# A change to a kernel

A Trainium2 kernel in raw Bass. Each change is traced through the code before it is run; then its result is given, and at the end why.

## The inputs

From the reference program:

~~~python
D_MODEL = 1024
BATCH = 1
SEQ = 256
DEPTH = 1
GRID_W = 64
CTX_LEN = 256
N_HEADS = 6
QK_NOPE_DIM = 128
QK_ROPE_DIM = 64
V_HEAD_DIM = 128
Q_LORA_RANK = 384
KV_LORA_RANK = 256
MLA_WIDTH = N_HEADS * V_HEAD_DIM
FOURIER_GROUPS = 4
FOURIER_GROUP_DIM = 64
FOURIER_WIDTH = FOURIER_GROUPS * FOURIER_GROUP_DIM
MIX_WIDTH = MLA_WIDTH + FOURIER_WIDTH
IN_PROJ_WIDTH = FOURIER_WIDTH + Q_LORA_RANK + KV_LORA_RANK + QK_ROPE_DIM
ROPE_BASE = 10000.0
Q_BLOCK = 128
N_EXPERTS = 32
TOP_K = 4
D_FF = 1024
SWIGLU_LIMIT = 7.0
SWIGLU_ALPHA = 1.702
EXPERT_BLOCK = 128
RMS_EPS = 1e-6
N_MOD = 6
DEPTH_2 = 2
HEAD_DIM = 64
MOBA_HEADS = D_MODEL // (2 * HEAD_DIM)
MOBA_BLOCK = 256
MOBA_TOPK = 3
NSA_HEADS = D_MODEL // (2 * HEAD_DIM)
NSA_KV_GROUPS = 2
NSA_HEADS_PER_GROUP = NSA_HEADS // NSA_KV_GROUPS
NSA_CMP_BLOCK = 32
NSA_CMP_STRIDE = 16
NSA_CMP_HIDDEN = 256
NSA_SLC_BLOCK = 64
NSA_TOPN = 16
NSA_WINDOW = 512
NSA_FORCE_SCORE = 1e6
FOX_HEADS = D_MODEL // HEAD_DIM
NEG_INF = -1e30
def setup_inputs(seed=0):
    out = dict(first_inputs(seed))
    for name, value in second_inputs(seed + 1).items():
        if name != "x":
            out[name + "_2"] = value
    return out
def setup_inputs(seed=0):
    import zlib
    import numpy as np
    out = dict(_drawn_inputs(seed))
    spreads = {}
    factors = {'norm_ffn_post': 3.228,
     'norm_q_lat': 7.241,
     'norm_kv_lat': 2.799,
     'b_router': 2.773,
     'b_gate': 8.0,
     'b_up': 8.0,
     'b_down': 8.0,
     'mix_norm_2': 5.627,
     'cmp_pos_k_2': 8.0,
     'final_norm_2': 2.869}
    for name, (base, spread) in spreads.items():
        noise = np.random.default_rng([zlib.crc32(name.encode()), seed]).standard_normal(out[name].shape)
        drawn = base * np.exp(spread * noise) if base else spread * noise
        out[name] = __import__('jax').numpy.asarray(drawn.astype(out[name].dtype))
    for name, factor in factors.items():
        out[name] = (out[name] * factor).astype(out[name].dtype)
    return out
~~~

## The kernel

This version passes the check below. Parts that the changes do not touch are left out, as marked.

~~~python
import math
from contextlib import ExitStack
import numpy as np
import concourse.bass as bass
import concourse.mybir as mybir
F32 = mybir.dt.float32
I32 = mybir.dt.int32
U32 = mybir.dt.uint32
ALU = mybir.AluOpType
ACT = mybir.ActivationFunctionType
AX = mybir.AxisListType.X
P = 128
D = 1024
C = D // P
SEQ = 256
QT = SEQ // P
NEG = -1e30
HEADS = 6
NOPE, ROPE, VDIM = 128, 64, 128
QLAT, KVLAT = 384, 256
FOUR = 256
IN_W = FOUR + QLAT + KVLAT + ROPE
EPS = 1e-6
EXPERTS, TOPK, FF = 32, 4, 1024
SLOTS = 64
SPARE = (SEQ * TOPK) // (SLOTS + 1)
PASSES = EXPERTS + SPARE + 1
LIMIT, ALPHA = 7.0, 1.702
PARTS = 10
PLACE = (1, 2, 9, 3, 4, 5, 6, 7, 8, 0)
TURN_EXPERTS = 5
PAD = 16
MARK = 2.0 * SEQ
HD = 64
EVEN_IN = 2840
MQ, MK, MV, NQ, KC, VC, KSL, VSL, KWN, VWN, GZ = 0, 512, 1024, 1536, 2048, 2176, 2304, 2432, 2560, 2688, 2816
ODD_IN = 3088
# ... lines 38 to 43 stand in the diff
_at = 0
for _name, _n in (("pre", 8), ("mix", 16), ("mlp", 16), ("qlat", 3), ("kvlat", 2), ("c", 8), ("cctx", 8), ("bmod", 16),
                  ("post", 8), ("ffn", 8), ("fpost", 8)):
    ROWS[_name] = (_at, _n)
    _at += _n
NROWS = _at
CONST = {}
_at = 0
for _name, _n in (("ident", P), ("ones", P), ("tri", QT * SEQ), ("iota", P), ("causal", QT * SEQ), ("cmpvalid", QT), ("etri", EXPERTS), ("gate16", 16), ("pad", 6),
                  ("twin", HD), ("heads16", 8), ("swap", P), ("ccos", P), ("csin", P), ("rank", QT * SEQ),
                  ("cos", SEQ), ("sin", SEQ), ("ncos", QT * SEQ), ("nsin", QT * SEQ), ("pad_last", 64)):
    CONST[_name] = (_at, _n)
    _at += _n
NCONST = _at
LASTING = CONST["swap"][0]
def shape_constants():
    out = np.zeros((P, NCONST), np.float32)
    buckets = np.zeros((BUCKETS, 2, 512), np.float32)
    def put(name, a):
        a = np.asarray(a, np.float32)
        a = a.reshape(a.shape[0], -1)
        at, n = CONST[name]
        out[:a.shape[0], at:at + n] = a
    eye = np.eye(P)
    put("ident", eye)
    put("ones", np.ones((P, P)))
    swap = np.zeros((P, P))
    for i in range(P // 2):
        swap[2 * i + 1, 2 * i] = -1.0
        swap[2 * i, 2 * i + 1] = 1.0
    put("swap", swap)
    k = np.arange(HD)
    ang = 2 * np.pi * np.outer(k, k) / HD
    put("ccos", np.kron(np.eye(2), np.cos(ang)))
    put("csin", np.kron(np.eye(2), np.sin(ang)))
    n = np.arange(SEQ)
    incl = (n[:, None] <= n[None, :]).astype(np.float32).reshape(QT, P, SEQ).transpose(1, 0, 2)
    ranking = (n[:, None] < n[None, :]).astype(np.float32) + MARK * np.eye(SEQ)
    put("tri", incl)
    put("rank", ranking.reshape(QT, P, SEQ).transpose(1, 0, 2))
    half = ROPE // 2
    inv = (1.0 / (np.float32(10000.0) ** (np.arange(0, half, 2, dtype=np.float32) / np.float32(half)))).astype(np.float32)
    row = (n // 64).astype(np.float32)
    col = (n % 64).astype(np.float32)
    a = np.concatenate([row[:, None] * inv, col[:, None] * inv], axis=-1)
    put("cos", np.tile(np.repeat(np.cos(a).T, 2, axis=0), (2, 1)))
    put("sin", np.tile(np.repeat(np.sin(a).T, 2, axis=0), (2, 1)))
    big = 2 * np.pi * (np.outer(n, n) % SEQ) / SEQ
    norm = 1.0 / math.sqrt(SEQ * HD)
    put("ncos", (np.cos(big) * norm).reshape(QT, P, SEQ).transpose(1, 0, 2))
    put("nsin", (-np.sin(big) * norm).reshape(QT, P, SEQ).transpose(1, 0, 2))
    put("iota", np.tile(np.arange(P), (P, 1)))
    nf = np.maximum(n, 1).astype(np.float32)
    large = 16 + (np.log(nf / np.float32(16)) / np.float32(math.log(64)) * np.float32(16)).astype(np.int32)
# ... lines 98 to 116 left out
def bcast_row(ap, n):
    return bass.AP(ap.tensor, ap.offset, [[0, P], [1, n]])
# ... lines 119 to 141 left out
def cst(m, name, rows=P, lo=0, n=None):
    at, width = CONST[name]
    src = m.consts
    if at >= LASTING:
        src, at = m.early, at - LASTING
    return src[0:rows, at + lo:at + (width if n is None else lo + n)]
# ... lines 148 to 150 left out
def spread(ap, n):
    return ap.rearrange("p (a b) -> p a b", b=1).to_broadcast([ap.shape[0], ap.shape[1], n])
# ... lines 153 to 162 left out
def stage_first(nc, m, t):
# ... lines 164 to 207 left out
    rows = uT.rearrange("p j n -> p (j n)")[:, 0:P]
    mods = rb_kv
    buckets = zone[0:BUCKETS, D:2 * D].rearrange("b (j n) -> b j n", j=2)
    line = m.brows[0:16, 0:512]
# ... lines 212 to 251 left out
    m.toeplitz_out, m.brows_in = m.lasting("toeplitz_out"), m.lasting("brows_in")
# ... lines 253 to 301 left out
    with nc.Block() as block:
# ... lines 303 to 317 left out
        def _(sp):
# ... lines 319 to 348 left out
            for b, name in enumerate(("norm_attn_post", "norm_ffn_pre")):
                for half in range(2):
                    sp.dma_start(gainrow[32 * half:32 * (half + 1), b, :], bass.AP(t[name].tensor, 512 * half, [[0, 32], [1, 512]])).then_inc(
# ... lines 352 to 363 left out
            sp.wait_ge(m.toeplitz_out, 16)
# ... lines 365 to 381 left out
        def _(pe):
# ... lines 383 to 391 left out
            pe.transpose(ps[:, 0, 0:NROWS], rows[0:NROWS, :], ident[0:NROWS, 0:NROWS]).then_inc(rows_t, 1)
# ... lines 393 to 637 left out
            for c in range(C):
                pe.matmul(ps[:, 3, 0:EXPERTS], modc[:, 0, c:c + 1].to_broadcast([P, P]), wr[:, c, :], start=(c == 0), stop=False)
# ... lines 640 to 697 left out
        def _(act):
            early = 2 * P
            act.dma_start(m.consts[:, 0:early], t["consts"][:, 0:early]).then_inc(consts_in, 16)
            for name, src in (("c", t["c"]), ("cctx", t["c_ctx"]), ("bmod", t["b_mod"]), ("pre", t["norm_attn_pre"]),
# ... lines 702 to 705 left out
                act.dma_start(rows[at:at + n, :], bass.AP(src.tensor, 0, [[P, n], [1, P]])).then_inc(rows_in, 16)
# ... lines 707 to 720 left out
            act.copy(silu32[:, :, 0:2], m.silu[:]).then_inc(silu_ready, 1)
            act.wait_ge(mods_ps, 1)
            act.copy(mods[:, 0:SEQ], ps[:, 5, 0:SEQ]).then_inc(mods_sb, 1)
            def modulated(dst, bank, which):
                for c in range(4):
                    act.activation(dst[:, c, :], ps[:, bank + c // 2, (c % 2) * SEQ:(c % 2 + 1) * SEQ], ACT.Identity,
                                   bias=modv[:, c, which:which + 1], scale=gain[:, c, which:which + 1]).then_inc(h_a, 1)
            act.wait_ge(gain_ready, 1)
            act.wait_ge(x_ps, 1)
            modulated(hT, 0, 0)
            act.wait_ge(mods_ps, 2)
            act.copy(mods[:, SEQ:2 * SEQ], ps[:, 0, 0:SEQ]).then_inc(mods_sb, 1)
            act.wait_ge(ctx_in, 16)
            for i in range(QT):
                act.wait_ge(ssum, QT + i)
                act.activation(flat[:, 0:D], ctx_sb[:, i, :], ACT.Square, accum_out=stats[:, 2 + i:3 + i]).then_inc(ssum, 1)
            act.wait_ge(ssum, 4)
            act.activation(stats[:, 6:8], stats[:, 2:4], ACT.Sqrt, scale=1.0 / D, bias=m.eps[:, 0:1]).then_inc(stds, 1)
            def latent(bank, half, dst, sq_dst, w):
                src = ps[:, bank, half * SEQ:(half + 1) * SEQ]
                act.activation(dst, src, ACT.Copy, scale=w)
                return act.activation(sq_dst, src, ACT.Square)
            def kv(bank, half, j, k):
                return latent(bank, half, kvlatT[:, k, j * SEQ:(j + 1) * SEQ], sq_kv[:, k, j * SEQ:(j + 1) * SEQ], col(m, "kvlat", k))
            def q(bank, half, k):
                return latent(bank, half, qlatT[:, k, :], sq_q[:, k, :], col(m, "qlat", k))
            act.wait_ge(gain_ready, 2)
            act.wait_ge(x_ps, 2)
            act.dma_start(buckets, t["buckets"]).then_inc(tab_in, 16)
            modulated(hcT, 0, 1)
            act.wait_ge(proj_ps, 1)
            q(4, 0, 0)
            q(4, 1, 1).then_inc(proj_a, 1)
            act.wait_ge(proj_ps, 2)
            q(5, 0, 2)
            kv(5, 1, 0, 0).then_inc(proj_a, 1)
            act.wait_ge(proj_ps, 3)
            act.wait_ge(proj_v, 1)
            kv(6, 0, 0, 1).then_inc(proj_a, 1)
            act.wait_ge(var_ps, 1)
            act.activation(rb_q, ps[:, 5, 0:SEQ], ACT.Sqrt, scale=1.0 / QLAT, bias=m.eps[:, 0:1]).then_inc(std_ok, 1)
            act.wait_ge(proj_ps, 5)
            kv(4, 0, 1, 0)
            kv(4, 1, 1, 1).then_inc(proj_a, 1)
            act.wait_ge(var_ps, 2)
            act.activation(rb_kv, ps[:, 6, :], ACT.Sqrt, scale=1.0 / KVLAT, bias=m.eps[:, 0:1]).then_inc(std_ok, 1)
            act.wait_ge(var_ps, 3)
            act.activation(stats[:, 8:12], ps[:, 2, 0:4], ACT.Sqrt, scale=1.0 / KVLAT, bias=m.eps[:, 0:1]).then_inc(std_ok, 1)
            act.wait_ge(rope_ps, 1)
            act.wait_ge(proj_ps, 6)
            act.copy(qrope[:, 0:2, :].rearrange("p a n -> p (a n)"), ps[:, 4, :])
            act.copy(qrope[:, 2, :], ps[:, 7, 0:SEQ]).then_inc(rope_sb, 1)
            act.wait_ge(zeroed, 1)
            act.wait_ge(four_ps, 1)
            blocks = ps[:, 5, 0:4 * HD].rearrange("p (a b n) -> p a b n", a=2, b=2)
# ... lines 776 to 783 stand in the diff
                act.activation(val[:, i, :], ps[:, a:a + 2, :].rearrange("p a n -> p (a n)")[:, 0:HEADS * VDIM], ACT.Copy,
                               scale=stats[:, 12 + i:13 + i]).then_inc(val_sb, 1)
            values(0, 0)
            act.wait_ge(four_ps, 2)
            act.copy(vs.rearrange("p a i n -> p (a i n)"), ps[:, 2:4, :].rearrange("p a n -> p (a n)")).then_inc(four_sb, 1)
            values(1, 5)
            act.wait_ge(four_ps, 3)
            act.copy(mixT[:, HEADS:HEADS + 2, :].rearrange("p a n -> p (a n)"), ps[:, 2, :]).then_inc(four_sb, 1)
            values(2, 0)
            values(3, 5)
            def exp(h):
                act.wait_ge(s_neg, h + 1)
                if h >= 2:
                    act.wait_ge(pt_ps, h - 1)
                for i in range(QT):
                    act.activation(prob[:, h % 2, i, :], ps[:, 2 * (h % 2) + i, :], ACT.Exp, bias=top[:, 4 * h + i:4 * h + i + 1],
                                   scale=SCALE, accum_out=top[:, 4 * h + 2 + i:4 * h + 3 + i]).then_inc(s_exp, 1)
            def take(h):
                act.wait_ge(pt_ps, h + 1)
                if h:
                    act.wait_ge(pv_ps, h)
                act.copy(probT[:, 0:2, :].rearrange("p a n -> p (a n)"), ps[:, 4, :]).then_inc(pt_a, 1)
            def store(h):
                act.wait_ge(pv_ps, h + 1)
                act.copy(mixT[:, h, :], ps[:, 4, 0:SEQ]).then_inc(pv_sb, 1)
            exp(0)
            exp(1)
            take(0)
            store(0)
            take(1)
            store(1)
            exp(2)
            exp(3)
            take(2)
            store(2)
            take(3)
            store(3)
            exp(4)
            exp(5)
            take(4)
            store(4)
            take(5)
            act.wait_ge(msum_ps, 1)
            for b in range(2):
                act.copy(mrow[0:64, b, :], ps[0:64, 2 + b, :]).then_inc(msum_sb, 1)
            store(5)
            act.activation(idle, m.eps[:, 0:1], ACT.Sqrt)
            def row(n, bank, dst):
                act.wait_ge(row_ps, n)
                act.copy(dst[:, 0:512], ps[:, bank, :]).then_inc(row_a, 1)
            def mix_power(i):
                for half in range(2):
                    k = 2 * i + half
                    act.wait_ge(mix_ps, k + 1)
# ... lines 838 to 871 left out
            for half in range(2):
                act.copy(m.now[EXPERTS * half:EXPERTS * (half + 1), :], pick[:, 0:1].to_broadcast([EXPERTS, SLOTS])).then_inc(now_sb, 1)
# ... lines 874 to 877 left out
        def _(v):
            v.memset(m.eps[:, 0:1], EPS)
            v.memset(m.eps[:, 1:2], EPS2).then_inc(m.init, 1)
            def normalize(dst, src, j):
# ... lines 882 to 884 left out
                for i in range(QT):
                    v.tensor_scalar(dst[:, i, :], src[:, i, :], stats[:, 4 + 2 * j + i:5 + 2 * j + i], None, ALU.mult).then_inc(normed, 1)
# ... lines 887 to 889 left out
            def modulation(g, bank):
# ... lines 891 to 894 left out
                for b in range(2):
                    raw = ps[:, bank, b * P:(b + 1) * P].rearrange("p (s h t) -> p s h t", s=2, h=2)[:, :, :, 0:2]
                    v.tensor_tensor(parts[:, :, g, :, b, :], raw, bias[:, :, g, :, b, :].to_broadcast([P, 2, 2, 2]), ALU.add).then_inc(modv_ready, 1)
# ... lines 898 to 901 left out
            def modulated(dst, bank, which):
                for c in range(4, C):
                    v.tensor_scalar(dst[:, c, :], ps[:, bank + c // 2, (c % 2) * SEQ:(c % 2 + 1) * SEQ], gain[:, c, which:which + 1],
# ... lines 905 to 947 left out
            v.tensor_tensor(line, ps[0:16, 6, :], buckets[0:16, 1, :], ALU.add).then_inc(line_ready, 1)
            modulate_all(3)
            three = lambda a: a.rearrange("p (b n) -> p b n", b=1).to_broadcast([P, 3, SEQ])
            two = lambda a: a.rearrange("p (b n) -> p b n", b=1).to_broadcast([P, 2, SEQ])
# ... lines 952 to 1036 left out
            def row(n, bank, dst):
                v.wait_ge(row_ps, n)
                v.tensor_copy(dst[:, 512:D], ps[:, bank, :]).then_inc(row_v, 1)
# ... lines 1040 to 1120 left out
            v.tensor_tensor(tmp[:, 0, 0:4], ps[0:EXPERTS, 5, 0:1].to_broadcast([EXPERTS, 4]), limits[:], ALU.is_gt).then_inc(more_ok, 1)
# ... lines 1122 to 1149 left out
def expert_rows(t, e, k):
# ... lines 1151 to 1154 left out
    return w[0, bass.ds(e, 1), k * 512:(k + 1) * 512, :].rearrange("e (p a) n -> p (e a) n", p=P)
def stage_experts(nc, m, t):
# ... lines 1157 to 1175 left out
    def last_before(eng, e):
        at = slice(1 + EXPERTS + e, 2 + EXPERTS + e) if isinstance(e, int) else bass.ds(e + (1 + EXPERTS), 1)
# ... lines 1178 to 1182 left out
    with nc.Block() as block:
# ... lines 1184 to 1225 left out
        def _(pe):
# ... lines 1227 to 1261 left out
            def combine(stop, done):
                for i in range(QT):
                    for half in range(2):
                        rows = slice(SLOTS * half, SLOTS * (half + 1))
                        mm = pe.matmul(ps[:, COMB + 2 * i + half, :], selT[rows, i, :], y[rows, :], start=False, stop=stop,
                                       skip_group_check=True)
                mm.then_inc(done, 1)
# ... lines 1269 to 1312 left out
            with pe.Fori(0, EXPERTS // TURN_EXPERTS) as turn:
                for v in range(TURN_EXPERTS):
                    first = first_pass(pe, bass.ds(turn * TURN_EXPERTS + (1 + v), 1), v)
                    expert(v, turn, first, first_pass(pe, bass.ds(turn * TURN_EXPERTS + (2 + v), 1)))
# ... lines 1317 to 1322 left out
        def _(act):
# ... lines 1324 to 1328 left out
            for half in range(2):
                rest = slice(SLOTS * half + EXPERTS, SLOTS * (half + 1))
                zero = m.consts[rest, CONST["iota"][0]:CONST["iota"][0] + 1].to_broadcast([EXPERTS, 512])
# ... lines 1332 to 1353 left out
        def _(v):
            n = passes(v)
            iota = cst(m, "iota", P, 0, SLOTS)
            twice = iota.rearrange("p (a n) -> p a n", a=1).to_broadcast([P, 2, SLOTS])
            with v.Fori(0, n) as i:
                v.wait_ge(x_ps, i + 1)
                for j in range(QT):
                    ins = v.tensor_scalar(sel[:, j, :], iota, m.keys[:, j, bass.ds(i + 1, 1)], None, ALU.is_equal)
                ins.then_inc(sel_ok, 1)
                v.wait_ge(selt_ps, i)
                for j in range(QT):
                    ins = v.tensor_scalar(selg[:, j, :, :], twice, m.keys[:, j, bass.ds(i, 1)], m.gates[:, j, bass.ds(i, 1)],
# ... lines 1366 to 1368 left out
                v.tensor_copy(now[:], m.pick[:, bass.ds(i + 1, 1)].to_broadcast([2 * EXPERTS, SLOTS])).then_inc(now_ok, 1)
# ... lines 1370 to 1464 left out
class Turnover:
# ... lines 1466 to 1491 left out
    def scale(self, v, k, src, scale, dst, done):
        twice = scale.rearrange("p (a n) -> p a n", a=1).to_broadcast([P, 2, SEQ])
        v.tensor_tensor(dst.rearrange("p (a n) -> p a n", a=2), src.rearrange("p (a n) -> p a n", a=2), twice, ALU.mult).then_inc(self.scaled, 1)
        v.wait_ge(self.scaled, done)
# ... lines 1496 to 1514 left out
def stage_second(nc, m, t):
# ... lines 1516 to 1584 left out
    up_t = [[rows.rearrange("p a n -> p (a n)").rearrange("p (j k n) -> p j k n", j=4, k=4) for rows in two]
# ... lines 1586 to 1609 left out
    wv_in, toe_n_in, toe_m_in, cmp_in, small_in, mv_in, eout_in, oout_in, fox_in, row_in, out_done = (
        m.sem(f"s_{n}") for n in ("wv_in", "toe_n_in", "toe_m_in", "cmp_in", "small_in", "mv_in", "eout_in", "oout_in", "fox_in",
# ... lines 1612 to 1626 left out
    turns = [Turnover(m, n, sems, gain, banks, sq, acc[:]) for n, (gain, banks) in enumerate((
        (("mix", 0), ()), (("mlp", 0), (6, 7, 0, 1)), (("mix", 8), (6, 7, 0, 1)), (("mlp", 8), (2, 3, 4, 5))))]
    up_ps, relu_ok, sqr_ok, var_ps, var_ok, r2_ok, split_ok, couple_ps, product_ps, first_ok, mid_ok, block_ok = (
        m.sem(f"mlp_{n}") for n in ("up_ps", "relu_ok", "sqr_ok", "var_ps", "var_ok", "r2_ok", "split_ok", "couple_ps", "product_ps",
                                    "first_ok", "mid_ok", "block_ok"))
    up_t_ok, up_s_ok, up_first, up_sum = (m.sem(f"mlp_{n}") for n in ("up_t_ok", "up_s_ok", "up_first", "up_sum"))
    xb_ps, xb_ok, fsq, fbias, fstd, finv, fgain, pgain, fdone_p, fdone_a, fdone_v = (
        m.sem(f"fin_{n}") for n in ("xb_ps", "xb_ok", "fsq", "fbias", "fstd", "finv", "fgain", "pgain", "done_p", "done_a", "done_v"))
    UP = (((2, 3, 4, 5), (6, 7, 0, 1)), ((6, 7, 0, 1), (2, 3, 4, 5)))
    UP_AT = {1: (0, 0), 6: (0, SEQ), 2: (1, 0), 7: (1, SEQ), 5: (2, 0), 4: (2, SEQ), 3: (3, 0)}
    W1_TURNS = (3, 3, 2)
    PRODUCTS = ((1, 6, 7, 5, 3, 4, 2), (1, 6, 7, 5, 4, 3, 2))
    BANKS = ((6, 7, 0, 2, 3, 4, 5), (2, 3, 4, 5, 6, 7, 0))
    HI, LO = slice(0, 512), slice(512, D)
    W1 = [stack(t["mlp_w1_2"][layer]) for layer in range(2)]
    W2 = [t["mlp_w2_2"][layer].rearrange("(g h i p) n -> p g i h n", p=P, h=2, i=2) for layer in range(2)]
    def product_bank(layer, n):
        return ps[:, BANKS[layer][PRODUCTS[layer].index(n)], :]
    def quarters(layer, c):
        w = mlp_w2[layer][c % 4]
        return w[:, 0, LO], w[:, 0, HI], w[:, 1, LO], w[:, 1, HI]
    def hidden(c):
        low = 4 * (c // 2) + c % 2
        return hid4[:, low, 0:P], hid4[:, low + 2, 0:P], hid4[:, low, P:SEQ], hid4[:, low + 2, P:SEQ]
    def up_quarters(layer, g):
        w = mlp_w1[layer][g % 3]
        return w[:, 0:4, 0:SEQ], w[:, 0:4, SEQ:], w[:, 4:C, 0:SEQ], w[:, 4:C, SEQ:]
    TOKENS = (hT[:, 0:4, 0:P], hT[:, 4:C, 0:P], hT[:, 0:4, P:SEQ], hT[:, 4:C, P:SEQ])
    def up_place(layer, g, n):
        b, at = UP_AT[n]
        return ps[:, UP[layer][g % 2][b], at:at + SEQ].rearrange("p (i n) -> p i n", i=2)
    def up_bank_done(layer, g, b):
        return 4 * (GROUPS * layer + g) + (4 if g == 0 else b + 1)
    with nc.Block() as block:
        @block.gpsimd
        def _(pool):
            m.clear_last(pool)
            pool.memset(probC[:], NEG).then_inc(zeroed, 1)
            pool.memset(blocks[:, :, :, NCMP:32:16], 0.0).then_inc(zeroed, 1)
            pool.wait_ge(pair_ps, 4)
            pool.memset(lf, 0.0).then_inc(zeroed, 1)
            pool.wait_ge(row_in, 16)
            for n, half in enumerate((HI, LO)):
                pool.wait_ge(block_ok, 5 + n)
                pool.tensor_tensor(y[:, 1, half], m.x[:, 1, half], final_row[:, half], ALU.mult).then_inc(pgain, 1)
            pool.wait_ge(pgain, 2)
            pool.wait_ge(finv, 1)
            for half in (HI, LO):
                pool.tensor_scalar(y[:, 1, half], y[:, 1, half], small[:, 19:20], None, ALU.mult).then_inc(fdone_p, 1)
        @block.sync
        def _(sp):
            src = stack(t["even_w_in_2"][0])
            for a, lo, n in ((0, VSL, 128), (128, VWN, 128), (256, GZ, 24)):
                sp.dma_start(wv[:, :, a:a + n], src[:, :, lo:lo + n]).then_inc(wv_in, 16)
# ... lines 1681 to 1688 stand in the diff
                for j, name in enumerate(("cmp_pos_k_2", "cmp_pos_v_2")):
                    flat = bass.AP(t[name].tensor, 0, [[1, P], [P, 16]])
                    sp.dma_start(pos[:, j, :], flat).then_inc(small_in, 16)
            for twice in range(2):
                sp.dma_start(w2k[:, :, HD * twice:HD * (twice + 1)], stack(t["cmp_k_w2_2"][0])).then_inc(small_in, 16)
            sp.dma_start(w2v[:], stack(t["cmp_v_w2_2"][0])).then_inc(small_in, 16)
            for j, name in enumerate(("cmp_k_w1_2", "cmp_v_w1_2")):
                sp.dma_start(cmp_w1[:, j, :, :], stack(t[name][0])).then_inc(cmp_in, 16)
            sp.wait_ge(proj_ps, 1 + ORDER.index("vc"))
            sp.dma_start(w_mv, src[:, :, MV:MV + 512]).then_inc(mv_in, 16)
            sp.wait_ge(proj_ps, 1 + ORDER.index("nq3"))
            toeplitz(toe_m, 0, 8, toe_m_in)
            sp.wait_ge(proj_ps, 1 + ORDER.index("hid"))
            for j in range(2):
                sp.dma_start(w_out[j], stack(t["even_w_out_2"][0, 512 * j:512 * j + 512, :])).then_inc(eout_in, 16)
            sp.wait_ge(proj_ps, 1 + ORDER.index("mv1"))
            def group(layer, g):
                sp.dma_start(mlp_w1[layer][g % 3], W1[layer][:, :, 512 * g:512 * g + 512]).then_inc(w1_in[g % 3], 16)
            def couple(layer, c):
                sp.dma_start(mlp_w2[layer][c % 4], W2[layer][:, c // 2, c % 2, :, :]).then_inc(w2_in[c % 4], 16)
            group(0, 0)
            sp.wait_ge(proj_ps, 1 + ORDER.index("mk3"))
            group(0, 1)
            group(0, 2)
            odd = stack(t["odd_w_in_2"][0])
            sp.wait_ge(pair_ps, 4)
            sp.dma_start(wf, odd[:, :, 3 * D - 16:]).then_inc(fox_in, 16)
            sp.dma_start(bf, bcast_row(t["odd_b_forget_2"], 16)).then_inc(fox_in, 16)
            sp.dma_start(final_row, bcast_row(t["final_norm_2"], D)).then_inc(row_in, 16)
            for g in range(3, GROUPS):
                sp.wait_ge(up_ps, 4 * (g - 2))
                group(0, g)
            sp.wait_ge(up_ps, 4 * (GROUPS - 2))
            couple(0, 0)
            couple(0, 1)
            sp.wait_ge(up_ps, 4 * (GROUPS - 1))
            couple(0, 2)
            couple(0, 3)
            sp.dma_start(w_fq[0], odd[:, :, 0:512]).then_inc(fqk_in[0][0], 16)
            sp.wait_ge(up_ps, 4 * GROUPS)
            sp.dma_start(w_fk[0], odd[:, :, D:D + 512]).then_inc(fqk_in[1][0], 16)
            for c in range(4, PAIRS):
                sp.wait_ge(couple_ps, c - 3)
                couple(0, c)
            sp.wait_ge(couple_ps, PAIRS - 2)
            sp.dma_start(w_fval[0], odd[:, :, 2 * D:2 * D + 512]).then_inc(fval_in[0], 16)
            sp.wait_ge(product_ps, 7)
            sp.dma_start(w_fq[1], odd[:, :, 512:D]).then_inc(fqk_in[0][1], 16)
            sp.dma_start(w_fk[1], odd[:, :, D + 512:2 * D]).then_inc(fqk_in[1][1], 16)
            sp.dma_start(w_fval[1], odd[:, :, 2 * D + 512:3 * D]).then_inc(fval_in[1], 16)
            sp.wait_ge(proj_ps, 1 + ORDER.index("fk3"))
            for j in range(2):
                sp.dma_start(odd_w_out[j], stack(t["odd_w_out_2"][0, 512 * j:512 * j + 512, :])).then_inc(oout_in, 16)
            sp.wait_ge(proj_ps, 1 + ORDER.index("v01"))
# ... lines 1743 to 1760 left out
            for i, half, done, n in ((1, HI, fdone_p, 1), (1, LO, fdone_p, 2), (0, HI, fdone_a, 1), (0, LO, fdone_v, 1)):
                sp.wait_ge(done, n)
# ... lines 1763 to 1765 left out
        def _(pe):
# ... lines 1767 to 1780 left out
            def columns(bank, w, at, h_ready, done):
# ... lines 1782 to 1784 left out
                mm.then_inc(done, 1)
            def tokens(bank, w, i, n, done):
                for c in range(C):
                    mm = pe.matmul(ps[:, bank, 0:n], hT[:, c, i * P:(i + 1) * P], w[:, c, 0:n], start=(c == 0), stop=(c == C - 1))
                mm.then_inc(done, 1)
# ... lines 1790 to 1806 left out
            def variance(turn, bank, done):
# ... lines 1808 to 1810 left out
                mm.then_inc(done, 1)
# ... lines 1812 to 2067 left out
            def scores_f(u):
# ... lines 2069 to 2073 left out
                attn.scores(pe, 12 + u, fqT[:, u, :], fkT[:, u, :], lambda hd: (
                    cst(m, "ident", P, HD * hd + u, 1)[HD * hd:HD * (hd + 1), :].to_broadcast([HD, P]), ncumT[HD * hd:HD * (hd + 1), :]))
# ... lines 2076 to 2170 left out
        def _(act):
# ... lines 2172 to 2188 left out
            def values(base, name, dst, i, got):
                n, _, _ = place(name)
                act.wait_ge(proj_ps, n + 1)
                ins = act.activation(dst, ps[:, base + n % 2, 0:dst.shape[1]], ACT.Copy, scale=small[:, 4 + i:5 + i])
# ... lines 2193 to 2216 left out
            for h in range(2):
                again = ps[:, b, 64 * h + 32:64 * h + 64].rearrange("p (g a n) -> p g a n", g=2, a=1).to_broadcast([P, 2, 4, 16])
# ... lines 2219 to 2332 left out
        def _(v):
# ... lines 2334 to 2370 left out
            def up_sums(layer, g):
                n = GROUPS * layer + g
                rows, cols = (slice(4 * g, 4 * g + 2), slice(4 * g + 2, 4 * g + 4)), (slice(0, P), slice(P, SEQ))
# ... lines 2374 to 2376 left out
                v.tensor_tensor(u2, up_place(layer, g, 6), first, ALU.add).then_inc(up_sum, 1)
                v.wait_ge(up_ps, up_bank_done(layer, g, 1))
                v.tensor_tensor(hid4[:, rows[0], cols[0]], up_place(layer, g, 2), first, ALU.add).then_inc(up_sum, 1)
                v.wait_ge(up_sum, 7 * n + 1)
                v.tensor_tensor(u3, up_place(layer, g, 7), u2, ALU.add).then_inc(up_sum, 1)
                v.wait_ge(up_ps, up_bank_done(layer, g, 2))
                v.tensor_tensor(u4, up_place(layer, g, 5), u2, ALU.add).then_inc(up_sum, 1)
                v.wait_ge(up_sum, 7 * n + 3)
                v.tensor_tensor(hid4[:, rows[1], cols[1]], up_place(layer, g, 5), u3, ALU.add).then_inc(up_sum, 1)
                v.tensor_tensor(hid4[:, rows[0], cols[1]], up_place(layer, g, 4), u3, ALU.add).then_inc(up_sum, 1)
                v.wait_ge(up_ps, up_bank_done(layer, g, 3))
                if g == 1:
                    v.wait_ge(var_ps, layer + 1)
                v.wait_ge(up_sum, 7 * n + 4)
                v.tensor_tensor(hid4[:, rows[1], cols[0]], up_place(layer, g, 3), u4, ALU.add).then_inc(up_sum, 1)
            def inverses(n):
                v.wait_ge(st_std, 2 * n + 1)
                v.reciprocal(rb[:], std[:]).then_inc(st_ok, 1)
                v.wait_ge(st_std, 2 * n + 2)
                v.reciprocal(small[:, 4:6], small[:, 2:4]).then_inc(st_ok, 1)
            inverses(0)
            v.wait_ge(st_ok, 2)
            v.tensor_scalar(small[:, 6:8], small[:, 4:6], -1.0, None, ALU.mult).then_inc(st_ok, 1)
            def bank(name):
                n, _, _ = place(name)
                v.wait_ge(proj_ps, n + 1)
                return 6 + n % 2
            def query(name, dst):
                v.scalar_tensor_tensor(dst, ps[:, bank(name), 0:SEQ], HD ** -0.5, rb[:], ALU.mult, ALU.mult).then_inc(got_v, 1)
            def key(name, dst):
                v.tensor_tensor(dst, ps[:, bank(name), 0:SEQ], rb[:], ALU.mult).then_inc(got_v, 1)
            def key_twice(name, dst):
                b = bank(name)
                for g in range(2):
                    for half in range(2):
                        ins = v.tensor_tensor(dst[HD * half:HD * (half + 1), g, :], ps[HD * g:HD * (g + 1), b, 0:SEQ],
                                              rb[HD * g:HD * (g + 1), :], ALU.mult)
                ins.then_inc(got_v, 1)
            def token_pairs(name, dst):
                b = bank(name)
                for g in range(2):
                    v.tensor_tensor(dst[0:HD, g, :], ps[HD * g:HD * (g + 1), b, 0:SEQ], rb[HD * g:HD * (g + 1), :], ALU.mult)
                    ins = v.tensor_tensor(dst[HD:P, g, 0:SEQ - 1], ps[HD * g:HD * (g + 1), b, 1:SEQ], rb[HD * g:HD * (g + 1), 1:SEQ], ALU.mult)
                ins.then_inc(got_v, 1)
            def biased(u, h):
                v.wait_ge(attn.s_ps, u + 1)
                if u >= 3:
                    v.wait_ge(attn.pt_ps, u - 2)
                for i in range(QT):
                    ins = v.tensor_tensor(attn.part(u, i), attn.raw(u, i), toe(h)[:, :, i * P:i * P + (i + 1) * P], ALU.add)
                ins.then_inc(attn.biased, 1)
                attn.peak(v, u)
            def gate(u, p):
                b = 2 if u % 2 else 1
# ... lines 2431 to 2437 stand in the diff
            v.wait_ge(gates_ok, 1)
            v.reciprocal(gates[:], gates[:]).then_inc(gates_ok, 1)
            v.wait_ge(gates_ok, 2)
            for i in range(QT):
                g3 = gates[:, i, 0:24:3]
                v.tensor_scalar(g3, g3, cst(m, "cmpvalid", P, i, 1), None, ALU.mult).then_inc(gates_ok, 1)
            gate(0, 0)
            key_twice("kwn", kwnT)
            biased(1, 8)
            token_pairs("kc", kcT)
            gate(1, 0)
            token_pairs("vc", vcT)
            query("nq1", nqT[:, 1, :])
            biased(2, 10)
            v.wait_ge(small_in, 80)
            v.wait_ge(got_v, place("vc")[2])
            for j, src in enumerate((kcT, vcT)):
                for g in range(2):
                    for half in range(2):
                        tok = src[:, g, 16 * half:16 * half + 240].rearrange("p (n k) -> p k n", k=16)[:, 0:16:2, :]
                        v.tensor_tensor(blocks[:, j, 8 * half:8 * half + 8, g * 16:g * 16 + NCMP], tok,
                                        spread(pos[:, j, 8 * half:8 * half + 8], NCMP), ALU.add).then_inc(blocks_ok, 1)
            gate(2, 1)
            query("nq2", nqT[:, 2, :])
            biased(3, 10)
            gate(3, 1)
            query("nq3", nqT[:, 3, :])
            biased(4, 12)
            gate(4, 2)
            query("mq0", mqT[:, 0, :])
            key("mk0", mkT[:, 0, :])
            biased(5, 12)
            query("mq1", mqT[:, 1, :])
            gate(5, 2)
            biased(6, 14)
            v.wait_ge(got_a, place("w2")[1])
            v.tensor_tensor(vbd, vrep[:].rearrange("p (a n) -> p a n", a=1).to_broadcast([P, 8, HD]), spread(cst(m, "heads16"), HD),
                            ALU.mult).then_inc(vbd_ok, 1)
            gate(6, 3)
            v.wait_ge(c_ps, 1)
            v.wait_ge(zeroed, 1)
            for i in range(QT):
                n = 7 if i == 0 else NCMP
                out = probC[:, i * P:(i + 1) * P].rearrange("p (q h n) -> p h q n", h=2, n=16)[:, :, :, 0:n]
                raw = ps[:, 0:2, i * 64:(i + 1) * 64].rearrange("p h (q n) -> p h q n", n=16)[:, :, :, 0:n]
                at = i * P + CMP_BLOCK - 1
                late = slice(at, at + (n - 1) * CMP_STRIDE + 1, CMP_STRIDE)
                v.tensor_tensor(out[:, :, 0:3, :], raw[:, :, 0:3, :], toe_n.rearrange("p (q h) n -> p h q n", h=2)[:, :, :, late], ALU.add)
                v.tensor_tensor(out[:, :, 3, :], raw[:, :, 3, :], toe(14)[:, :, late], ALU.add).then_inc(c_bias, 1)
            v.wait_ge(c_bias, 2)
            v.tensor_reduce(ctop[:, 0, :], probC[:].rearrange("p (h n) -> p h n", n=16), AX, ALU.max).then_inc(c_peak, 1)
            v.wait_ge(c_peak, 1)
            v.tensor_tensor(probC[:].rearrange("p (h n) -> p h n", n=16), probC[:].rearrange("p (h n) -> p h n", n=16),
                            spread(ctop[:, 0, :], 16), ALU.subtract).then_inc(c_sub, 1)
            v.wait_ge(c_exp, 1)
            v.tensor_reduce(ctop[:, 1, :], probC[:].rearrange("p (h n) -> p h n", n=16), AX, ALU.add).then_inc(c_sum, 1)
            v.wait_ge(c_sum, 1)
            v.reciprocal(ctop[:, 1, :], ctop[:, 1, :]).then_inc(c_inv, 1)
            v.wait_ge(c_inv, 1)
            v.wait_ge(gates_ok, 4)
            csum = ctop[:, 1, :].rearrange("p (i h) -> p i h", i=QT)
            v.tensor_tensor(csum, csum, gates[:, :, 0:24:3], ALU.mult).then_inc(c_gated, 1)
            v.wait_ge(c_gated, 1)
            v.tensor_tensor(probC[:].rearrange("p (h n) -> p h n", n=16), probC[:].rearrange("p (h n) -> p h n", n=16),
                            spread(ctop[:, 1, :], 16), ALU.mult).then_inc(c_ready, 1)
            biased(7, 14)
# ... lines 2504 to 2510 stand in the diff
            query("mq3", mqT[:, 3, :])
            biased(9, 2)
            for j in range(2):
                b = bank(f"pc{j}")
                v.wait_ge(attn.stored, 4)
                out = mixT[:, 4 + 2 * j:6 + 2 * j, :].rearrange("p a n -> p (a n)")
                v.tensor_tensor(out, out, ps[:, b, :], ALU.add).then_inc(got_v, 1)
            attn.norm(v, 9)
            key("mk3", mkT[:, 3, :])
            biased(10, 4)
            attn.norm(v, 10)
            biased(11, 6)
            attn.norm(v, 11)
            up_weights(0, 0)
            turns[1].vector(v, collects=False)
            def split(layer, c):
                B11, B12, B21, B22 = quarters(layer, c)
                A11, A12, A21, A22 = hidden(c)
                S, T = s4[:, c % 3], t4[c % 3]
                base = 8 * (PAIRS * layer + c)
                v.wait_ge(w2_in[c % 4], 64 * layer + 16 * (c // 4 + 1))
                v.wait_ge(sqr_ok, GROUPS * layer + c // 2 + 1)
                if c in (1, 2):
                    v.wait_ge(up_ps, 4 * GROUPS if layer == 0 else 4 * (2 * GROUPS - 1))
                if c >= 3:
                    v.wait_ge(couple_ps, (PAIRS - 2) * layer + c - 2)
                v.tensor_tensor(T[:, 0, :], B12, B11, ALU.subtract).then_inc(split_ok, 1)
                v.tensor_tensor(S[:, 0, :], A21, A22, ALU.add).then_inc(split_ok, 1)
                v.tensor_tensor(T[:, 2, :], B22, B12, ALU.subtract).then_inc(split_ok, 1)
                v.wait_ge(split_ok, base + 2)
                v.tensor_tensor(T[:, 1, :], B22, T[:, 0, :], ALU.subtract).then_inc(split_ok, 1)
                v.tensor_tensor(S[:, 1, :], S[:, 0, :], A11, ALU.subtract).then_inc(split_ok, 1)
                v.tensor_tensor(S[:, 2, :], A11, A21, ALU.subtract).then_inc(split_ok, 1)
                v.wait_ge(split_ok, base + 5)
                v.tensor_tensor(T[:, 3, :], B21, T[:, 1, :], ALU.subtract).then_inc(split_ok, 1)
                v.tensor_tensor(S[:, 3, :], A12, S[:, 1, :], ALU.subtract).then_inc(split_ok, 1)
            def expand(layer, turn):
                up_tokens(layer, turn)
                for g in range(1, GROUPS):
                    up_weights(layer, g)
                    up_sums(layer, g - 1)
                    if g == 2:
                        inverse_variance(layer, UP[layer][1][3], SEQ)
                split(layer, 0)
                up_sums(layer, GROUPS - 1)
                for c in range(1, PAIRS):
                    split(layer, c)
            r20, r21 = small[:, 8:9], small[:, 9:10]
            x11, x12, x21, x22 = m.x[:, 0, LO], m.x[:, 0, HI], m.x[:, 1, LO], m.x[:, 1, HI]
            def scaled(layer, n, order, scale, other, out):
                if order is not None:
                    v.wait_ge(product_ps, 7 * layer + order)
                return v.scalar_tensor_tensor(out, product_bank(layer, n), scale, other, ALU.mult, ALU.add)
            def inverse_variance(layer, bank, at):
# ... lines 2565 to 2673 left out
            v.wait_ge(mid_ok, 12)
            v.wait_ge(fsq, 1)
            v.tensor_scalar(small[:, 15:16], small[:, 12:13], 1.0 / D, EPS2, ALU.mult, ALU.add).then_inc(fbias, 1)
            scaled(1, 3, 6, r20, x12, x12).then_inc(block_ok, 1)
            v.wait_ge(row_in, 16)
            v.wait_ge(block_ok, 7)
            v.tensor_tensor(y[:, 0, HI], x12, final_row[:, HI], ALU.mult).then_inc(fgain, 1)
            v.wait_ge(fstd, 1)
            v.reciprocal(small[:, 19:20], small[:, 17:18]).then_inc(finv, 1)
            scaled(1, 2, 7, r20, x11, x11).then_inc(block_ok, 1)
            v.wait_ge(block_ok, 8)
            v.tensor_tensor(y[:, 0, LO], x11, final_row[:, LO], ALU.mult).then_inc(fgain, 1)
            v.wait_ge(fsq, 3)
            v.tensor_scalar(small[:, 14:15], small[:, 10:11], 1.0 / D, EPS2, ALU.mult, ALU.add).then_inc(fbias, 1)
            v.wait_ge(fstd, 2)
            v.reciprocal(small[:, 18:19], small[:, 16:17]).then_inc(finv, 1)
            v.wait_ge(finv, 2)
            v.wait_ge(fgain, 2)
            v.tensor_scalar(y[:, 0, LO], y[:, 0, LO], small[:, 18:19], None, ALU.mult).then_inc(fdone_v, 1)
STAGES = (stage_first, stage_experts, stage_second)
def program(nc, t):
    m = Memory(nc)
    m.cols = m.sb("cols", [P, NROWS])
    m.eps = m.sb("eps", [P, 2])
    m.one = m.sb("one", [P, 1])
    m.silu = m.sb("silu", [P, C, 2])
    m.g2c = m.sb("g2c", [P, C])
    pad = m.sb("pad", [P, PAD])
    m.ring = m.sb("ring", [P, 4 * PARTS, D])
    m.x = m.sb("x_sb", [P, QT, D])
    m.hT = m.sb("hT", [P, C, SEQ])
    m.spare = m.sb("spare", [P, D])
    m.xT = m.sb("xT", [P, C, SEQ])
    m.consts = m.sb("consts_sb", [P, LASTING])
    m.early = m.sb("early_consts", [P, NCONST - LASTING])
    m.ps = m.stack.enter_context(nc.psum_tensor("ps", [P, 8, 512], F32))
    m.init = m.lasting("init")
    for stage in STAGES:
        stage(nc, m, t)
        m.end_stage()
_INS = ["x", "c", "ctx", "c_ctx", "w_mod", "b_mod", "norm_attn_pre", "norm_attn_post", "norm_ffn_pre", "norm_ffn_post",
        "w_in", "norm_q_lat", "norm_kv_lat", "w_q_up", "w_kv_up", "w_fourier", "w_out", "w_router", "b_router",
        "w_gate", "b_gate", "w_up", "b_up", "w_down", "b_down", "rel_bias_2", "mix_norm_2", "mlp_norm_2", "even_w_in_2",
        "even_w_out_2", "cmp_pos_k_2", "cmp_pos_v_2", "cmp_k_w1_2", "cmp_k_w2_2", "cmp_v_w1_2", "cmp_v_w2_2",
        "odd_w_in_2", "odd_b_forget_2", "odd_w_out_2", "mlp_w1_2", "mlp_w2_2", "final_norm_2"]
def kernel(**inputs):
    import concourse.bacc as bacc
    from concourse.bass_utils import run_bass_kernel_spmd
    nc = bacc.Bacc("TRN2", target_bir_lowering=False, num_devices=1, dynamic_dma_scratch_size=1024)
    arrays, t = {}, {}
    for name in _INS:
        a = np.ascontiguousarray(inputs[name])
        arrays[f"in_{name}"] = a
        t[name] = nc.dram_tensor(f"in_{name}", a.shape, mybir.dt.from_np(a.dtype), kind="ExternalInput").ap()
# ... lines 2728 to 2734 stand in the diff
    return r.results[0]["out"]
~~~

## The check

Each version is built for the chip and then run in the instruction-level simulator with its race detector on. The run must end, and the outputs must be finite and agree with the reference within bounds. A version can fail by a data race, a semaphore race, a deadlock, NaN or inf, wrong values, a read of memory that it has not written, or a refusal by the build. The simulator fills memory that was never written with NaN and refuses most reads of bytes that still belong to an earlier tile.

## Change 1, to the kernel above

~~~diff
--- before.py
+++ after.py
@@ -38,6 +38,8 @@
 CMP_BLOCK, CMP_STRIDE, CMP_HID = 32, 16, 256
 NCMP = (SEQ - CMP_BLOCK) // CMP_STRIDE + 1
 BUCKETS = 32
+TOE_COPIES = 32
+TOE_ROW = 512 * TOE_COPIES
 DFF2 = 4096
 EPS2 = 1e-5
 ROWS = {}
@@ -776,8 +778,8 @@
             act.copy(bd[0:HD, :, :, 0:HD], blocks[0:HD]).then_inc(four_sb, 1)
             act.copy(bd[HD:P, :, :, HD:P], blocks[HD:P]).then_inc(four_sb, 1)
             act.wait_ge(line_ready, 1)
-            src = line[:, 0:511].rearrange("h (a n) -> h a n", a=1).to_broadcast([16, P, 511])
-            act.dma_start(bass.AP(t["toeplitz"].tensor, 0, [[P * 512, 16], [511, P], [1, 511]]), src).then_inc(m.toeplitz_out, 16)
+            src = line.rearrange("h (a n) -> h a n", a=1).to_broadcast([16, TOE_COPIES, 512])
+            act.dma_start(bass.AP(t["toeplitz"].tensor, 0, [[TOE_ROW, 16], [512, TOE_COPIES], [1, 512]]), src).then_inc(m.toeplitz_out, 16)
             def values(i, a):
                 act.wait_ge(val_ps, i + 1)
                 act.wait_ge(rb_ok, 3)
@@ -1681,8 +1683,9 @@
             sp.wait_ge(m.toeplitz_out, 16)
             def toeplitz(dst, h, n, done):
                 for i in range(QT):
-                    rows = bass.AP(t["toeplitz"].tensor, h * P * 512 + SEQ - 1 - P * i, [[510, P], [P * 512, n], [1, (i + 1) * P]])
-                    sp.dma_start(dst[:, :, i * P:i * P + (i + 1) * P], rows).then_inc(done, 16)
+                    for a in range(0, P, TOE_COPIES):
+                        rows = bass.AP(t["toeplitz"].tensor, h * TOE_ROW + SEQ - 1 - P * i - a, [[511, TOE_COPIES], [TOE_ROW, n], [1, (i + 1) * P]])
+                        sp.dma_start(dst[a:a + TOE_COPIES, :, i * P:i * P + (i + 1) * P], rows).then_inc(done, 16)
             toeplitz(toe_n, 8, 6, toe_n_in)
             toeplitz(toe(14), 14, 2, toe_n_in)
             with nc.allow_non_contiguous_dma(reason="small columns"):
@@ -2431,7 +2434,7 @@
                 attn.norm(v, u, gates[:, :, 6 * p + b:6 * p + b + 4:3], u + 1)
             key_twice("ksl", kslT)
             query("nq0", nqT[:, 0, :])
-            v.wait_ge(toe_n_in, 64)
+            v.wait_ge(toe_n_in, 256)
             biased(0, 8)
             v.wait_ge(got_a, 2)
             v.tensor_scalar(gates[:], gates[:], 1.0, None, ALU.add).then_inc(gates_ok, 1)
@@ -2504,7 +2507,7 @@
             key("mk1", mkT[:, 1, :])
             gate(7, 3)
             query("mq2", mqT[:, 2, :])
-            v.wait_ge(toe_m_in, 32)
+            v.wait_ge(toe_m_in, 128)
             biased(8, 0)
             key("mk2", mkT[:, 2, :])
             attn.norm(v, 8)
@@ -2728,7 +2731,7 @@
     arrays["in_consts"], arrays["in_buckets"] = shape_constants()
     t["buckets"] = nc.dram_tensor("in_buckets", (BUCKETS, 2, 512), F32, kind="ExternalInput").ap()
     t["consts"] = nc.dram_tensor("in_consts", (P, NCONST), F32, kind="ExternalInput").ap()
-    t["toeplitz"] = nc.dram_tensor("toeplitz", (16, P * 512), F32, kind="Internal").ap()
+    t["toeplitz"] = nc.dram_tensor("toeplitz", (16, TOE_ROW), F32, kind="Internal").ap()
     t["out"] = nc.dram_tensor("out", (1, SEQ, D), F32, kind="ExternalOutput").ap()
     program(nc, t)
     r = run_bass_kernel_spmd(nc, [arrays], core_ids=[0])
~~~

### Trace

1. The hunks, in order.
   - (a) Constants `TOE_COPIES = 32` and `TOE_ROW = 512 * TOE_COPIES` = 16384.
   - (b) Stage one, ScalarE queue: the DMA from `line` to DRAM `toeplitz` now writes 32 copies of 512 per head, where it wrote 128 copies of 511. Semaphore `m.toeplitz_out`.
   - (c) Stage two, SP queue: `toeplitz()` issues four 32-partition DMAs per `i`, where it issued one of 128. Row stride 511, head stride 16384, start shifted by `- a`. Buffers `toe_n`, `toe(14)`, `toe_m`.
   - (d) `toe_n_in` wait 64 becomes 256.
   - (e) `toe_m_in` wait 32 becomes 128.
   - (f) The DRAM tensor becomes (16, 16384).

2. Hunk (a). Both names are set at module level, ahead of every function body that uses them and of `kernel`, which sizes the tensor. `TOE_ROW` is an int usable as a shape and a stride. This closes.

3. Hunk (b), source. `line = m.brows[0:16, 0:512]` is a two-dimensional view, so `line.rearrange("h (a n) -> h a n", a=1)` gives [16, 1, 512], and the broadcast gives [16, 32, 512] with step 0 in the middle. The source now includes column 511, which the earlier slice left out. Who writes it? `v.tensor_tensor(line, ps[0:16, 6, :], buckets[0:16, 1, :], ALU.add).then_inc(line_ready, 1)` covers all 512 columns of `line` in one instruction. The buckets array is (32, 2, 512), and its view takes 512 columns. ScalarE's queue has `act.wait_ge(line_ready, 1)` directly before the DMA. The new column is thus written and ordered by the same increment as the others. Its value matters only if a reader reaches index 511, which step 5 tests.

4. Hunk (b), destination. The pattern [[16384, 16], [512, 32], [1, 512]] from offset 0 ends at 15·16384 + 31·512 + 511 = 262143. The tensor holds 16·16384 = 262144 elements. The element count matches the source, 16·32·512. Does any element get named twice, which the Trainium skill's DMA page warns against for destinations? Rows are 512 long with step 512, and heads are 32·512 long with step 16384, so each element is named once. A repeated source is allowed by the same page. The last dimension is contiguous on both sides and the partition comes from dim 0 of the SBUF side. At 512 runs of 2048 bytes the descriptor count is far below 65,535 per engine. The write fills the whole tensor, so no DRAM byte of it stays unwritten.

5. Hunk (c), values. The element wanted at partition p, column j, half i is `line[255 - 128i - p + j]`; the old code gives it, since 255 − 128i + 510p + j = 511p + (255 − 128i − p + j). The new address for q = p − a is 255 − 128i − a + 511q + j = 512q + (255 − 128i − (a + q) + j). That is copy q, index 255 − 128i − p + j, the same element, provided the index stays in 0..511.
   - First trip, i=0, a=0: offset 255; q=0, j=0 gives index 255; q=31, j=127 gives 255 − 31 + 127 = 351.
   - Middle trip, i=0, a=96: offset 159; q=31, j=0 gives index 128.
   - i=1, a=0: offset 127; q=0, j=255 gives index 382, the maximum.
   - Last trip, i=1, a=96: offset 31; q=31, j=0 gives address 31 + 15841 = 15872 = 512·31, index 0.

   Indices run 0..382, so no read crosses into another copy and column 511 is never read.

6. Hunk (c), bounds. The largest address inside a head is 127 + 511·31 + 255 = 16223, below 16384. For heads 14 and 15 the base is 14·16384 plus one step of 16384, so the largest flat address is 15·16384 + 16223 = 261983, below 262144. Heads 8..13 and 0..7 lie lower. The starting offset is smallest at h=0, i=1, a=96: 31, not negative.

7. Hunk (c), destination. `dst[a:a + TOE_COPIES, :, i * P:i * P + (i + 1) * P]` takes partitions 0..31, 32..63, 64..95, 96..127, and columns 0..127 for i=0 or 128..383 for i=1. The four slices together equal the old single slice, with no overlap. Do shapes agree? Destination [32, n, 128(i+1)], source [[511, 32], [16384, n], [1, 128(i+1)]]: equal, n being 6, 2 or 8. Only dim 0 steps partitions. The inner variable `a` is local to `toeplitz`, so the earlier `for a, lo, n` loop is not disturbed.

8. Is the DRAM read ordered after the DRAM write? They are on different queues, and the Trainium skill states that queue placement orders nothing between DMAs; only the full completion count does. `sp.wait_ge(m.toeplitz_out, 16)` stands directly before `def toeplitz`. The semaphore is named through `m.lasting` and has one increment of 16, still attached to the single writing DMA. All reads follow that wait on SP, so this closes on the printed line.

9. Hunk (d), counts. `toeplitz(toe_n, 8, 6, toe_n_in)` issues 2·4 = 8 DMAs, 128; `toeplitz(toe(14), 14, 2, toe_n_in)` another 8, 128. The total is 256, equal to the new wait. Several DMAs share one semaphore, and the skill warns that partial counts say nothing about which landed; a wait for the whole total requires every increment. `biased(0, 8)` and the later reads, `toe(14)` in the `c_bias` loop included, follow it in VectorE's code. The value can be met, so no hang arises.

10. Hunk (e). `toeplitz(toe_m, 0, 8, toe_m_in)` issues 8 DMAs, 128, the new wait. `biased(8, 0)` follows. Its issue still stands behind `sp.wait_ge(proj_ps, 1 + ORDER.index("nq3"))`, which guards the same destination bytes as before. Could a left-out line wait on either semaphore with an old count? The printed VectorE readers all sit behind the two changed waits; nothing shown indicates another.

11. Hunk (f). `kind="Internal"` is kept, and the size agrees with steps 4 and 6. The stage-one line `sp.wait_ge(m.toeplitz_out, 16)` still sees its 16.

12. Weighing. Addresses, bounds, counts and order all agree. The riskiest new access is the stride-511 read at i=1, a=96, q=31, which touches index 0 of copy 31 exactly without slipping below. `SEQ - 1 - P * i - a` closes it, and `sp.wait_ge(m.toeplitz_out, 16)` orders it. The forecast is a pass.

Verdict before the run: it passes the check (chance of passing: 93 in 100).

### Result

The version passed the check. It also gave the right result on a Trainium2 chip.

## Why change 1 passed

A near version failed with a semaphore race:

~~~text
SemaphoreRace: DVE (I-6252) waits for semaphore $102 s_toe_n_in >= 64, which can be met by SP (I-3172) (incremented it to 16), SP (I-3173) (incremented it to 32), SP (I-3174) (incremented it to 48), SP (I-3175) (incremented it to 64) and also by SP (I-3184) (incremented it to 208), SP (I-3185) (incremented it to 224), SP (I-3186) (incremented it to 240), SP (I-3187) (incremented it to 256): on hardware the wait may pass after either.
~~~

From that version to this one:

~~~diff
--- before.py
+++ after.py
@@ -2435,5 +2435,5 @@
             key_twice("ksl", kslT)
             query("nq0", nqT[:, 0, :])
-            v.wait_ge(toe_n_in, 64)
+            v.wait_ge(toe_n_in, 256)
             biased(0, 8)
             v.wait_ge(got_a, 2)
@@ -2508,5 +2508,5 @@
             gate(7, 3)
             query("mq2", mqT[:, 2, :])
-            v.wait_ge(toe_m_in, 32)
+            v.wait_ge(toe_m_in, 128)
             biased(8, 0)
             key("mk2", mkT[:, 2, :])
~~~

The easiest place to break was the completion count. `toeplitz()` now issues four DMAs per `i`, so `toeplitz(toe_n, 8, 6, toe_n_in)` and `toeplitz(toe(14), 14, 2, toe_n_in)` issue 8 each: 16 × 16 = 256. `toeplitz(toe_m, 0, 8, toe_m_in)` gives 8 × 16 = 128. The waits `v.wait_ge(toe_n_in, 256)` and `v.wait_ge(toe_m_in, 128)` equal those totals, so no subset of the DMAs can meet them.

The near version differs only in those two lines. Its message names the wait `s_toe_n_in >= 64` and lists SP increments running up to 256. With 16 DMAs in flight on one semaphore, 64 can be made of engine increments from different transfers. The DMA skill page states this rule: when DMAs in flight share a semaphore, a partial count does not tell which bytes have landed. `biased(0, 8)` could then read `toe_n` too early. The old `toe_m_in >= 32` is likely the same fault; the message does not name it.

The addresses hold as well: 511q + (255 − 128i − a) + j falls on index 255 − 128i − p + j of copy q = p − a, between 0 and 382, within a row of 512.

The trace in hindsight. The forecast was right. Steps 9 and 10 decided it, with totals 256 and 128 equal to the waits; step 5 closed the address map. Recounted: 16·16384 = 262144, index maximum 382, largest head address 16223, last trip 31 + 15841 = 15872 = 512·31. Step 10 left open whether an unprinted line waits on either semaphore with an old count; the pass settles that for the checker. The chip run, also right, shows the reshaped DMAs giving correct values there.

To carry over. When a change splits a DMA into several on one semaphore, recount every wait on it: on a semaphore shared by DMAs in flight, a wait for their data must demand the full total.
